# A change to a kernel

A Trainium2 kernel in Tile. Each change is traced through the code before it is run; then its result is given, and at the end why.

## The inputs

From the reference program:

~~~python
D_MODEL = 2048
BATCH = 1
SEQ = 256
DEPTH = 1
DEC_BATCH = 8
DEC_SEQ = 4
PAST_LEN = 2048
PAGE_SIZE = 128
MIX_WIDTH = D_MODEL
ATTN_WIDTH = MIX_WIDTH // 2
HG_WIDTH = MIX_WIDTH - ATTN_WIDTH
QK_DIM = 64
V_DIM = 2 * QK_DIM
ATTN_HEADS = ATTN_WIDTH // V_DIM
ATTN_KV_HEADS = ATTN_HEADS // 2
ATTN_GROUP = ATTN_HEADS // ATTN_KV_HEADS
HG_EXPAND = 128
HG_V_DIM = 128
HG_HEADS = HG_WIDTH // HG_V_DIM
HG_F_DIM = HG_HEADS * HG_EXPAND
Q_COLS = ATTN_HEADS * 2 * QK_DIM
K_COLS = ATTN_KV_HEADS * 2 * QK_DIM
V_COLS = ATTN_KV_HEADS * V_DIM
IN_COLS = Q_COLS + K_COLS + V_COLS + 2 * HG_F_DIM + 2 * HG_WIDTH
Q_BLOCK = 128
HG_CHUNK = 64
N_GROUPS = 4
EXPERTS_PER_GROUP = 4
N_EXPERTS = N_GROUPS * EXPERTS_PER_GROUP
TOP_K_INNER = 2
D_FF_EXPERT = D_MODEL // 4
NORM_EPS = 1e-6
ALIBI_MAX_BIAS = 8.0
kernel_name = "hymba_diffattn_hgrn2_hmoe_step"
~~~

The reference program's inputs, by name, type and shape:

~~~text
x_prompt: float32 [1, 256, 2048]
x_sample: float32 [8, 4, 2048]
cache_k: float32 [1, 160, 128, 4, 128]
cache_v: float32 [1, 160, 128, 4, 128]
state_hgrn: float32 [1, 8, 8, 128, 128]
page_table: int32 [8, 16]
c_prompt: float32 [1, 2048]
c_sample: float32 [8, 2048]
norm1_g: float32 [1, 2048]
norm2_g: float32 [1, 2048]
w_ada: float32 [1, 2048, 12288]
b_ada: float32 [1, 12288]
w_in: float32 [1, 2048, 6144]
q_norm_g: float32 [1, 64]
k_norm_g: float32 [1, 64]
lambda_q1: float32 [1, 64]
lambda_k1: float32 [1, 64]
lambda_q2: float32 [1, 64]
lambda_k2: float32 [1, 64]
subln_g: float32 [1, 128]
hg_lower_bound: float32 [2, 1024]
hg_norm_g: float32 [1, 128]
w_out: float32 [1, 2048, 2048]
w_router_group: float32 [1, 2048, 4]
b_router_group: float32 [1, 4]
w_router_expert: float32 [1, 4, 2048, 4]
b_router_expert: float32 [1, 4, 4]
w_exp_gate: float32 [1, 16, 2048, 512]
w_exp_up: float32 [1, 16, 2048, 512]
w_exp_down: float32 [1, 16, 512, 2048]
~~~

## The kernel

This version passes the check below. Parts that the changes do not touch are left out, as marked.

~~~python
from contextlib import ExitStack, contextmanager
from itertools import islice
import numpy as np
import concourse.bass as bass
import concourse.tile as tile
import concourse.bacc as bacc
from concourse import mybir
from concourse.bass import ds
F32 = mybir.dt.float32
F32R = mybir.dt.float32r
I32 = mybir.dt.int32
U8 = mybir.dt.uint8
AF = mybir.ActivationFunctionType
OP = mybir.AluOpType
AX = mybir.AxisListType
PSUM = bass.MemoryType.PSUM
D = 2048
KC = 16
NP_TOK = 256
NS_TOK = 32
NT = NP_TOK + NS_TOK
# ... lines 22 to 28 left out
LEVELS = (64, 32, 16, 8, 4, 2, 1)
# ... lines 30 to 55 left out
M3 = 8
# ... lines 57 to 60 left out
def _tables():
# ... lines 62 to 96 left out
    def level(h, q):
        same = (p[:, None] // (2 * h)) == (q // (2 * h))
        return same & (p[:, None] % (2 * h) < h) & (q % (2 * h) >= h)
    every, own = p[None, :], p[:, None] // 32 * 32 + np.arange(32)[None, :]
    ms = [level(64, every), level(32, every), level(2, every), level(1, every), np.eye(128, dtype=bool)]
    ms += [level(h, own) for h in LEVELS[2:]] + [p[:, None] == own]
    return cols, cst, np.ascontiguousarray(np.concatenate(ms, 1).astype(np.float32))
COLS, CST, CMASK = _tables()
def weave(*streams):
    live = [[g, n, 0] for g, n in streams if n]
    while live:
        s = min(live, key=lambda x: x[2] / x[1])
        try:
            next(s[0])
            s[2] += 1
        except StopIteration:
            live.remove(s)
class Step:
    def __init__(self, tc, io):
        self.tc, self.nc, self.io = tc, tc.nc, io
        self.flip = 0
# ... lines 118 to 123 stand in the diff
    def c(self, name, rows=128):
        a, b = COLS[name]
        return self.cst[0:rows, a:b]
    def mm(self, out, lhsT, rhs, start, stop):
        return self.queued(self.nc.tensor.matmul(out, lhsT=lhsT, rhs=rhs, start=start, stop=stop))
    def tr(self, out, in_):
        n = in_.shape[0]
        return self.queued(self.nc.tensor.transpose(out, in_, self.ident[0:n, 0:n]))
    def queued(self, m):
# ... lines 133 to 145 stand in the diff
        yield
        self.visiting = None
    def copy(self, out, in_):
        self.flip ^= 1
        if self.flip:
            self.nc.scalar.copy(out, in_)
        else:
            self.nc.vector.tensor_copy(out, in_)
    def slab(self, kind, shape):
        if kind == "exp" and self.once:
            ring, tag = self.once.pop()
# ... lines 157 to 162 left out
    def load(self, kind, dst, src):
        getattr(self.nc, QUEUE[kind]).dma_start(dst, src)
# ... lines 165 to 176 left out
    def misc(self, name):
        return self.bank("misc", name)
# ... lines 179 to 184 left out
    def start(self, const, small):
        nc, io = self.nc, self.io
        self.first = small
# ... lines 188 to 193 left out
        self.cmask = const.tile([128, CMASK.shape[1]], U8, name="cmask")
# ... lines 195 to 211 left out
        nc, io, small = self.nc, self.io, self.first
# ... lines 213 to 243 left out
        nc, io, small = self.nc, self.io, self.first
# ... lines 245 to 267 left out
        nc, io = self.nc, self.io
# ... lines 269 to 289 left out
        self.hT = self.mix.tile([128, KC, NT], F32, tag="mixT", name="hT")
# ... lines 291 to 316 left out
        row = self.mod.tile([128, 256], F32, name="row01", tag="row")
# ... lines 318 to 343 left out
    def ada(self, g):
        nc = self.nc
        row = self.mod.tile([128, 512], F32, name=f"mrow{g}", tag="row3" if g == 3 else "row")
        self.mrow[g] = row
        pm = self.bank("pm", "pm")
        for k in range(KC):
# ... lines 350 to 354 left out
            def products(h):
                for j in range(4):
                    self.mm(pm[32 * j:32 * j + 32, 256 * h:256 * h + 256], self.cT[:, k, :],
                            ws[h][:, 256 * j:256 * j + 256], k == 0 and h == 1, False)
# ... lines 359 to 368 left out
        if g < 5:
# ... lines 370 to 374 left out
            src = p.rearrange("p (h c j r) -> p h c j r", h=2, c=2, j=4)[:, :, :, :, 0:9]
# ... lines 376 to 383 left out
    def modulated(self):
        self.mt[0], self.mt[1] = (self.first.tile([128, KC, 9], F32, name=f"mt{g}") for g in range(2))
        hi, lo = (self.parts.tile([128, KC, NT], F32R, name=n) for n in ("hhi", "hlo"))
        hs = self.soon.tile([128, KC, NS_TOK], F32, name="hs")
        return hi, lo, hs
    def modulate(self, q, src):
# ... lines 390 to 392 left out
        hi, lo, hs = src
        ks = slice(q * 4, q * 4 + 4)
        for kc in range(q * 4, q * 4 + 4):
# ... lines 396 to 398 left out
            else:
                nc.vector.tensor_scalar(v, v, a[:, kc, 0:1], b[:, kc, 0:1], op0=OP.mult, op1=OP.add)
        v = h[:, ks, 256:288].rearrange("p k (b t) -> p k b t", t=4)
        w = hs[:, ks, :].rearrange("p k (b t) -> p k b t", t=4)
        bc = lambda m: m[:, ks, 1:9][:, :, :, None].to_broadcast([128, 4, 8, 4])
# ... lines 404 to 406 left out
        self.split(h[:, ks, :], hi[:, ks, :], lo[:, ks, :])
    def split(self, x, hi, lo):
        with self.tc.high_priority(offset=PRIO):
            self.nc.scalar.copy(hi, x)
            self.nc.vector.tensor_sub(lo, x, hi.bitcast(F32))
# ... lines 412 to 418 stand in the diff
        self.split(w.rearrange("p a b -> p (a b)"), hi, lo)
        return hi, lo
    def by_tokens(self, wname, blk, src, done):
        hi, lo, hs = src
        ps = {}
        def make(s):
# ... lines 425 to 429 left out
            def prep():
# ... lines 431 to 433 left out
                for k in range(2):
                    kc = s * 2 + k
                    for j in range(4):
                        self.mm(ps[2][32 * j:32 * j + 32, 0:128], hs[:, kc, :], w[:, k, j * 128:(j + 1) * 128],
# ... lines 438 to 455 left out
    def by_features(self, wname, blk, src, done):
        hi, lo = src[0:2]
# ... lines 458 to 462 left out
        def make(hs, s, ps):
# ... lines 464 to 471 left out
            def main():
                if s == 0:
                    ps.extend([self.acc("pf0"), self.acc("pf1")])
                for j in range(2):
                    for k in range(4):
                        kc = s * 4 + k
                        c0 = k * 256 + j * 128
                        self.mm3(ps[j][:, 0:NT], [x[:, c0:c0 + 128] for x in box["p"]],
                                 [hi[:, kc, :], lo[:, kc, :]], kc == 0, kc == KC - 1)
                    if s == 3:
                        after(done, hs * 2 + j, ps[j][:, 0:NT])
            return fetch, prep, main
        return [make(hs, s, ps) for hs, ps in ((0, []), (1, [])) for s in range(4)]
    def run(self, jobs, stops=()):
        nf = np_ = 0
        for i, (_, _, main) in enumerate(jobs):
            lim = min([x for x in stops if x > i] + [len(jobs)])
            while nf < min(i + 1 + AHEAD_JOBS, len(jobs)):
                jobs[nf][0]()
                nf += 1
            while np_ < min(i + 1 + AHEAD_PREP, lim):
# ... lines 493 to 498 stand in the diff
    def head_norm(self, x, n, out):
        nc = self.nc
        sq = self.wk.tile([128, 512], F32, tag="sq", name="sq")
# ... lines 502 to 504 left out
        nc.vector.tensor_reduce(ss[:, 0:n], sq[:, 0:n * 64].rearrange("p (g d) -> p g d", d=64), axis=AX.X, op=OP.add)
# ... lines 506 to 508 left out
    def got_k(self, p0, p1, p2):
        nc, io = self.nc, self.io
# ... lines 511 to 513 left out
        for i, p in enumerate((p0, p1)):
# ... lines 515 to 526 left out
        flat = kn[:, 0:2, :].rearrange("p g d -> p (g d)")
# ... lines 528 to 533 left out
        nc, io = self.nc, self.io
# ... lines 535 to 544 left out
    def got_q(self, blk):
        def done(j, p):
# ... lines 547 to 600 left out
    def prompt_attention(self, kv, qT, r, s):
        nc = self.nc
        dist = self.c("dist")
        for i in range(2):
            nk = 128 * (i + 1)
            L = self.wk.tile([128, 2, 2, 256], F32, tag="L", name="L", bufs=2)
# ... lines 607 to 638 left out
            po = self.misc("po")
# ... lines 640 to 644 left out
            on = self.wk.tile([128, 2, 128], F32, tag="on", name="on", bufs=1)
# ... lines 646 to 660 left out
    def got_f(self, half):
        def done(j, p):
# ... lines 663 to 668 left out
            nc.vector.tensor_scalar(self.hk[:, j, :], self.lf[:, j, :], self.noml[:, h:h + 1], self.oml[:, h:h + 1],
                                    op0=OP.mult, op1=OP.add)
            if j % 2:
                for q in (j - 1, j):
                    h = half * 4 + q
                    nc.scalar.activation(self.lf[:, q, :], self.lf[:, q, :], AF.Ln, bias=self.lb[:, h:h + 1],
                                         scale=self.oml[:, h:h + 1])
                for q in (j - 1, j):
                    for c in range(2):
                        v = self.lf[:, q, c * 128:(c + 1) * 128]
                        nc.vector.tensor_tensor_scan(v, self.ones, v, 0.0, op0=OP.mult, op1=OP.add)
# ... lines 680 to 682 left out
        return done
    def got_hq(self, half):
        def done(j, p):
            nc = self.nc
            if j == 0:
                self.hq = self.hga.tile([128, 4, NT], F32, name="hq", tag="hq")
# ... lines 689 to 697 stand in the diff
        v = lambda a: a.rearrange("p a (m z h) -> p a m z h", z=2, h=h)
        X, G_, K_, Q_ = v(x), v(G), v(k), v(q)
        hd, m = X.shape[1], X.shape[2]
        for a in range(hd):
            ref = G_[:, a, :, 0, h - 1:h].to_broadcast([128, m, h])
            nc.vector.tensor_sub(X[:, a, :, 0, :], ref, G_[:, a, :, 0, :])
            nc.vector.tensor_sub(X[:, a, :, 1, :], G_[:, a, :, 1, :], ref)
        nc.scalar.activation(x, x, AF.Exp)
        for a in range(hd):
            nc.vector.tensor_mul(X[:, a, :, 0, :], X[:, a, :, 0, :], K_[:, a, :, 0, :])
            nc.vector.tensor_mul(X[:, a, :, 1, :], X[:, a, :, 1, :], Q_[:, a, :, 1, :])
    def intra(self, half, pr):
        nc = self.nc
        if pr == 0:
            self.AT = [None, None, None]
            self.qG = self.hg.tile([128, 4, 160], F32, name="qG", tag="qG")
            self.kd = self.hg.tile([128, 2, 4, 128], F32, name="kd", tag="kd")
            self.eg = self.hg.tile([128, 4, 2], F32, name="eg", tag="eg")
        hs = slice(pr * 2, pr * 2 + 2)
        G, k, q = (a[:, hs, 0:256] for a in (self.lf, self.hk, self.hq))
        A = self.hg.tile([128, 2, 2, 128], F32, name="A", tag="A", bufs=2)
        nc.gpsimd.memset(A, 0.0)
        self.AT[pr] = A
# ... lines 721 to 732 stand in the diff
                    if h > 16:
                        cs = slice(c * 128, (c + 1) * 128)
                        self.mm(p[:, o * 128:(o + 1) * 128], l[:, a, cs], r[:, a, cs], True, True)
                        continue
                    for j in range(4):
                        cs = slice(c * 128 + j * 32, c * 128 + j * 32 + 32)
                        self.mm(p[32 * j:32 * j + 32, o * 32:(o + 1) * 32], l[:, a, cs], r[:, a, cs], True, True)
            if h > 16:
                nc.vector.copy_predicated(flat, self.cmask[:, i * 128:(i + 1) * 128][:, None, :].to_broadcast([128, 4, 128]),
                                          p.rearrange("p (a t) -> p a t", a=4))
# ... lines 743 to 748 stand in the diff
        e = self.hg.tile([128, 2, 256], F32, name="X", tag="X", bufs=2)
        for a in range(2):
            Gc = G[:, a, :].rearrange("p (c t) -> p c t", c=2)
            nc.vector.tensor_sub(e[:, a, :].rearrange("p (c t) -> p c t", c=2),
# ... lines 753 to 758 stand in the diff
                self.tr(p[:, (a * 2 + c) * 128:(a * 2 + c + 1) * 128], e[:, a, c * 128:(c + 1) * 128])
        self.copy(self.kd[:, :, hs, :].rearrange("p c a k -> p a c k"), p.rearrange("p (a c k) -> p a c k", a=2, c=2))
        nc.scalar.activation(self.qG[:, hs, 0:128], G[:, :, 128:256], AF.Exp)
        nc.vector.tensor_mul(self.qG[:, hs, 0:128], self.qG[:, hs, 0:128], q[:, :, 128:256])
        nc.scalar.activation(self.eg[:, hs, :], G[:, :, 127::128], AF.Exp)
    def intra_sample(self, half):
        nc = self.nc
        G, k, q = (a[:, :, 256:288] for a in (self.lf, self.hk, self.hq))
        A = self.hg.tile([128, 128], F32, name="As", tag="As")
        nc.gpsimd.memset(A, 0.0)
        self.As = A
        kk = self.hg.tile([128, 4, 32], F32, name="ks", tag="ks")
        qq = self.hg.tile([128, 4, 32], F32, name="qs", tag="qs")
# ... lines 772 to 786 stand in the diff
            nc.vector.tensor_sub(e[:, a, :].rearrange("p (b t) -> p b t", t=4),
# ... lines 788 to 793 stand in the diff
        self.copy(self.kds, p[:, 0:128])
        nc.scalar.activation(self.qG[:, :, 128:160], G, AF.Exp)
        nc.vector.tensor_mul(self.qG[:, :, 128:160], self.qG[:, :, 128:160], q)
        self.egs = self.hg.tile([128, 8, 4], F32, name="egs", tag="egs")
        nc.scalar.activation(self.egs.rearrange("p b h -> p h b"), Gb[:, :, :, 3], AF.Exp)
    def got_hi(self, half):
        def done(j, p):
            nc, io = self.nc, self.io
            if j == 0:
                self.hi = self.hg.tile([128, 1152], F32, name="hi", tag="hi")
                self.his = self.hg.tile([128, 4, 32], F32, name="his", tag="his")
            hi = self.hi
            if j % 2 == 0:
                self.hiT = self.hg.tile([128, 2, 256], F32, name="hiT", tag="X", bufs=2)
            self.copy(self.hiT[:, j % 2, :], p[:, 0:256])
# ... lines 809 to 849 stand in the diff
            ring, tag, bufs = ((self.hg, "st", STB), (self.cc, "kTc", KTB))[half and s < 2]
            st = ring.tile([128, 2, 4, 128], F32, tag=tag, name="st", bufs=bufs)
            for b in range(2):
                self.nc.sync.dma_start(st[:, b], self.io["state_hgrn"][0, s * 2 + b, half * 4:half * 4 + 4]
                                       .rearrange("h k v -> k h v"))
            self.states.append(st)
            yield
    def with_states(self, half, jobs):
        fetch, prep, main = jobs[0]
        def first():
            fetch()
# ... lines 861 to 903 stand in the diff
        w = n * 32
        g = self.mixT[:, 8 + half * 4:12 + half * 4, t0:t0 + w]
        self.nc.vector.scalar_tensor_tensor(g, t[:, 0:4 * w].rearrange("p (h t) -> p h t", h=4), self.hgain, g,
                                            op0=OP.mult, op1=OP.mult)
    def got_hg(self, half):
        def done(j, p):
            nc = self.nc
            g = self.mixT[:, 8 + half * 4 + j, :]
            nc.scalar.activation(g, p, AF.Tanh, scale=0.5)
            nc.vector.scalar_tensor_tensor(g, g, 1.0, p, op0=OP.add, op1=OP.mult)
        return done
    def pages(self, name, who):
        nc = self.nc
        src = self.io[name][0].rearrange("n p k d -> n p (k d)")
        n = src.shape[0]
        load = lambda q: nc.sync.value_load(self.ptab[0:1, q:q + 1], min_val=0, max_val=n - 1)
        if len(self.paged) > 1:
            with self.tc.issue_after(self.paged[-2]):
                regs = [load(q) for q in who]
# ... lines 923 to 929 left out
    def cache(self):
        nc = self.nc
        st = lambda name: self.small.tile([128, 1], F32, tag=name, name=name, bufs=3)
# ... lines 933 to 936 left out
        def new_tokens(pr):
# ... lines 938 to 942 left out
            L = self.cc.tile([128, 512], F32, tag="Lc", name="Lc", bufs=2)
# ... lines 944 to 952 left out
        def new_values(pr, L):
# ... lines 954 to 957 left out
            po = self.bank("cp", "poc")
# ... lines 959 to 968 left out
        def turned(w):
            kT = self.cc.tile([128, KV, 256], F32, tag="kTc", name="kTc", bufs=KTB)
            ts = [self.bank("ck", "pkc") for _ in range(2)]
            for k2, t in enumerate(ts):
                for k in range(2):
                    for q in range(2):
                        kk = 2 * k2 + k
# ... lines 976 to 979 left out
        def products(i, par, kT):
            pr, s = items[i]
            if par == 0:
                pls[i] = self.bank("cl", "plc")
            for h in (1, 0):
                for k in range(KV):
                    self.mm(pls[i][32 * k:32 * k + 32, h * 256:(h + 1) * 256], self.qB[:, 2 * pr + par, k, :],
                            kT[h][:, k, :], par == 0 and h == 1, par == 1 and h == 0)
        def weigh(i):
            pr, s = items[i]
            m, tot = run[pr]
            L = self.cc.tile([128, 512], F32, tag="Lc", name="Lc", bufs=2)
# ... lines 992 to 1044 left out
        pls, al, L, pT, po, wv = {}, {}, {}, {}, {}, {}
# ... lines 1046 to 1100 left out
    def router_weights(self, const):
        nc, io = self.nc, self.io
# ... lines 1103 to 1109 left out
        for i in range(20):
            src = a[0:16, i:512:4] if i < 4 else b[0:16, (i // 4 - 1) * 512 + i % 4:(i // 4) * 512:4]
# ... lines 1112 to 1117 left out
    def token_rows(self, g):
        t = self.ex.tile([128, 5, 512], F32, name=f"rows{g}")
        row = self.mrow[g]
# ... lines 1121 to 1134 left out
        self.copy(t[:, 4, :], p)
        yield t
    def mrow_at(self, k, j):
        return k % 2 * 2 + j // 2, k // 2 * 256 + j % 2 * 128
    def xs(self, i, cb):
# ... lines 1140 to 1144 left out
    def add_gated(self, ga, i, cb, p, eng):
# ... lines 1146 to 1149 left out
        x = self.xs(i, cb)
        eng.tensor_add(x, x, t[:, 0:n])
    def hs(self, i, cb):
        return self.h2[:, i * 2048 + cb * 512:i * 2048 + (cb + 1) * 512] if i < 2 else self.h2[:, 4096 + cb * 128:4224 + cb * 128]
# ... lines 1154 to 1160 stand in the diff
                for j in self.by_features("w_out", cb, src, lambda k, p, cb=cb: self.mixed(cb * 4 + k, p))]
        return self.run([jobs[i] for i in (0, 1, 2, 4, 5, 6, 3, 7)] + jobs[8:])
    def mixed(self, kc, p):
        nc = self.nc
        ga, A = self.mt[2], self.mt[4]
# ... lines 1166 to 1173 left out
        nc.vector.scalar_tensor_tensor(x, p[:, 0:256], ga[:, kc, 0:1], x, op0=OP.mult, op1=OP.add)
# ... lines 1175 to 1177 left out
        nc.scalar.activation(self.hA[:, k, :], x, AF.Copy, scale=A[:, kc, 0:1])
        nc.vector.tensor_mul(by_seq(self.hAs[:, k, :]), by_seq(xq), bc(A))
# ... lines 1180 to 1197 left out
    def residual(self, ring):
        nc, io = self.nc, self.io
# ... lines 1200 to 1232 left out
        self.h2 = self.mix.tile([128, 4608], F32, tag="mixT", name="h2")
    def by_rows(self):
        self.x = [self.ex.tile([128, 1024], F32, tag="x", name="x", bufs=4) for i in range(4)]
        self.x.append(self.ex.tile([128, 512], F32, name="x2"))
# ... lines 1237 to 1291 left out
    def route(self):
# ... lines 1293 to 1302 left out
        nc.vector.tensor_tensor(eq, lgg, mx.to_broadcast([128, 3, 4]), op=OP.is_equal)
# ... lines 1304 to 1319 left out
        flat = sel.rearrange("p i e -> p (i e)")
# ... lines 1321 to 1352 left out
    def onehot(self, pos, comb, ne, w):
# ... lines 1354 to 1359 left out
        flat = oh.rearrange("p i e w -> p i (e w)")
# ... lines 1361 to 1364 left out
        return flat, ohw.rearrange("p i e w -> p i (e w)")
    def onehot_t(self, ohw, sfx="", bufs=2):
        nc = self.nc
        p = self.misc("pohw")
        for i in range(3):
            n = 128 if i < 2 else 32
            self.tr(p[:, i * 128:i * 128 + n], ohw[0:n, i])
        ohT = self.ex.tile([128, NT], F32R, tag="ohT" + sfx, name="ohT", bufs=bufs)
        cs = self.ex.tile([128, 1], F32, tag="cs", name="cs", bufs=3)
        nc.vector.tensor_reduce(cs, p[:, 0:NT], axis=AX.X, op=OP.add)
        nc.vector.tensor_scalar(ohT, p[:, 0:NT], 0.0, None, op0=OP.is_gt)
        return ohT, cs
    def gather(self, oh, g, q):
        p = self.misc("pg")
        for k in range(4):
            kc = q * 4 + k
            o = p[:, k * 128:(k + 1) * 128]
            for i in range(2):
                c0 = i * 2048 + kc * 128
                self.mm(o, self.h2[:, c0:c0 + 128], oh[:, i, :], i == 0, False)
# ... lines 1385 to 1391 stand in the diff
    def weigh_up(self, sa, pu, cs):
        self.nc.vector.scalar_tensor_tensor(sa, sa, cs, pu, op0=OP.mult, op1=OP.mult)
    def turned(self, sa):
        p = self.misc("pht")
        for k in range(4):
            self.tr(p[:, k * 128:(k + 1) * 128], sa[:, k * 128:(k + 1) * 128])
        hT = self.ex.tile([128, 4, 128], F32, tag="hidT", name="hidT", bufs=2)
        self.copy(hT.rearrange("p k s -> p (k s)"), p)
        return hT
    def parts_y(self, py):
        hi, lo = (self.ex.tile([128, 512], F32R, tag=n, name=n, bufs=2) for n in ("yhi", "ylo"))
        self.nc.scalar.copy(hi, py)
        self.nc.vector.tensor_sub(lo, py, hi.bitcast(F32))
        return hi, lo
    def scatter(self, ys, ohT, ga, cb):
        nc = self.nc
        for i in range(2):
            p = self.misc("psc")
            for n, y in enumerate(ys):
# ... lines 1411 to 1413 left out
        own = ohT.bitcast(F32)[:, 256:288]
# ... lines 1415 to 1418 left out
    def fetches(self):
        nc, io = self.nc, self.io
        for pr in range(8):
# ... lines 1422 to 1427 left out
            for cb, n in self.down_parts(pr):
                for k in range(0, 4, 2 // n):
                    for e in (2 * pr, 2 * pr + 1):
                        w = self.slab("exp", [2, 512])
                        src = io["w_exp_down"][0, e, k * 128:(k + 2 // n) * 128, cb * 512:(cb + n) * 512]
# ... lines 1433 to 1444 left out
    def experts(self):
        nc, io = self.nc, self.io
# ... lines 1447 to 1456 left out
        def product(ps, pr, rest=None):
            for s in range(8):
                if rest and s % 2 == 0:
                    next(rest)
                ws = [self.fetch(), self.fetch()]
                for k in range(2):
                    kc = s * 2 + k
                    for e, r in enumerate(halves):
# ... lines 1465 to 1467 left out
        def scattered():
            while late:
                late.pop(0)()
        self.in_order = True
        pick(0)
        back, gates = self.by_rows(), self.token_rows(5)
        rows(0, 0, 1, 2, 3)
        T[0] = self.onehot_t(W[0])
# ... lines 1476 to 1482 stand in the diff
            ohT, cs = T[pr]
            self.weigh_up(sa, pu, cs)
            if pr < 7:
                rows(pr + 1, 0, 1, 2)
                T[pr + 1] = self.onehot_t(W[pr + 1])
            hT = self.turned(sa)
# ... lines 1489 to 1494 left out
            for cb0, n in self.down_parts(pr):
                pys = [self.acc("py") for _ in range(n)]
                for k in range(0, 4, 2 // n):
                    ws = [self.fetch(), self.fetch()]
                    for i in range(2):
                        py, kk = (pys[i], k) if n == 2 else (pys[0], k + i)
                        for e, r in enumerate(halves):
                            self.mm(py[r, :], hT[:, kk, r], ws[e][:, i, :], kk == 0, kk == 3)
# ... lines 1503 to 1516 left out
        nc, io = self.nc, self.io
# ... lines 1518 to 1523 left out
    def crowded(self, ga):
        tc, nc, io = self.tc, self.nc, self.io
        rv = nc.values_load(self.mosti[0:1, 0:1], min_val=0, max_val=NT)
        with tc.If(rv > CAP):
            e = self.ex.tile([128, 1], F32, name="ecount", tag="ecount")
            nc.vector.memset(e, 0.0)
            with tc.For_i(0, 16, 1) as ei:
                one = self.ex.tile([128, 16], F32, name="one", tag="one")
                nc.vector.tensor_scalar(one, self.c("iota")[:, 0:16], e, None, op0=OP.is_equal)
                pick = []
                for nm, src in (("pe1", self.posm), ("ce1", self.comb)):
                    t = self.ex.tile([128, 3, 16], F32, name=nm + "t", tag=nm + "t")
                    v = self.ex.tile([128, 3, 1], F32, name=nm, tag=nm)
                    nc.vector.tensor_mul(t, src, one[:, None, :].to_broadcast([128, 3, 16]))
                    nc.vector.tensor_reduce(v, t, axis=AX.X, op=OP.add)
                    pick.append(v)
                for base in (CAP, CAP + 128):
                    pos = self.ex.tile([128, 3, 1], F32, name="posb", tag="posb")
                    nc.vector.tensor_scalar(pos, pick[0], float(base), None, op0=OP.subtract)
                    oh, ohw = self.onehot(pos, pick[1], 1, 128)
                    ohT, cs = self.onehot_t(ohw, "x", 1)
                    pa, pu = self.acc("pa"), self.acc("pu")
                    for q in range(4):
                        hp = self.ex.tile([128, 4, 128], F32, tag="sa", name="hpx", bufs=1)
                        self.gather(oh, hp, q)
                        for k in range(4):
                            kc = q * 4 + k
                            for nm, ps in (("w_exp_gate", pa), ("w_exp_up", pu)):
                                w = self.de.tile([128, 512], F32, tag="hAb", name="wx", bufs=2)
# ... lines 1553 to 1559 stand in the diff
                        py = self.acc("py")
                        for k in range(4):
                            w = self.de.tile([128, 512], F32, tag="hAb", name="wx", bufs=2)
                            nc.sync.dma_start(w, io["w_exp_down"][0, ds(ei, 1), k * 128:(k + 1) * 128,
# ... lines 1564 to 1566 left out
                nc.vector.tensor_scalar(e, e, 1.0, None, op0=OP.add)
def chain(*gens):
    for g in gens:
        yield from g
def body(tc, nc, io, stop=None):
# ... lines 1572 to 1575 left out
        more = {"space": space} if space else {"side": side, "reuse_waits": "tile"}
        return tc.tile_pool(name=name, bufs=bufs, **more)
    def some(gen, n):
        return islice(gen, n), n
    with pool("const") as const, pool("ring0", bufs=R0) as r0, pool("ring1", bufs=R1) as r1, \
# ... lines 1581 to 1593 left out
        with pool("first") as s.first:
# ... lines 1595 to 1597 left out
            src = s.modulated()
            kk, vv = tok(2, s.got_k), tok(3, s.got_v)
            kv = [j for q in range(4) for j in kk[2 * q:2 * q + 2] + vv[2 * q:2 * q + 2]]
            early = s.run(kv + feat(0, s.got_q(0)) + feat(1, s.got_q(1)), (4, 8, 12))
            first = s.ada_quarter(0)
# ... lines 1603 to 1626 left out
        with pool("keep") as s.keep, pool("hga") as s.hga, pool("cc") as s.cc:
            s.use("attn")
            s.mixT = s.mix.tile([128, KC, NT], F32, tag="mixT", name="mixT")
            cache, mods = s.cache(), chain(s.ada(2), s.ada(3), s.ada(4), s.ada(5))
            with pool("att") as s.att, pool("wk") as s.wk:
                weave((early, 20), some(mods, M0))
                s.use("mid", pages=[r1] * R1 + [r2] * R2)
                weave((s.run(heads(0, "f")), 8), some(cache, C1))
            soon.close()
            with pool("hg") as s.hg:
                rest = s.run(heads(0, ORDER[0][1:]) + heads(1, ORDER[1]))
                weave(some(rest, H1), (cache, 69 - C1))
                s.use("late", ada=[r2] * R2 + [r1] * R1)
# ... lines 1640 to 1646 stand in the diff
            return
        with pool("de") as s.de, pool("ring3", bufs=R3) as r3:
            s.residual((r3, "w3"))
            weave((out, 25), some(mods, M4))
# ... lines 1651 to 1654 left out
            with pool("ex", "right") as s.ex:
                s.norm2()
                s.route()
                for _ in mods:
# ... lines 1659 to 1675 left out
    io = {n: nc.dram_tensor(n, a.shape, mybir.dt.from_np(a.dtype), kind="ExternalInput").ap() for n, a in arrays.items()}
    for n, shape in _OUTS:
        io[n] = nc.dram_tensor(n, shape, F32, kind="ExternalOutput").ap()
# ... lines 1679 to 1682 left out
~~~

## The check

Each version is built for the chip and then run in the instruction-level simulator with its race detector on. The run must end, and the outputs must be finite and agree with the reference within bounds. A version can fail by a data race, a semaphore race, a deadlock, NaN or inf, wrong values, a read of memory that it has not written, or a refusal by the build. The simulator fills memory that was never written with NaN and refuses most reads of bytes that still belong to an earlier tile. Tile gives a tile its slot at its first write; tiles of one tag take their slots in the order in which the code first writes them, while other ready work may be reordered; a deadlock over slots is found when the kernel is built. The race detector takes semaphore waits and drains, with what follows from them, as order. Queue order serves between TensorE's matmuls and transposes, except in the row-tile case below; on another engine it does not order a compute instruction's write after an earlier compute instruction's read, whatever the distance. It also counts as data races, when nothing orders them, two engines on one PSUM bank and 32-partition quadrant, reads included; two matmuls from different row tiles of one tiling mode into one bank and quadrant; and two Pool instructions in which different Q7 cores both read or both write the same 16 partitions, the cores being counted from each operand's start partition. A wait on an engine's compute instruction covers its earlier compute instructions. Most reads of SBUF or PSUM bytes last written under another tensor's name are refused, padding included.

## Change 1, to the kernel above

~~~diff
--- before.py
+++ after.py
@@ -118,6 +118,7 @@
         self.turns, self.nslab, self.nbank = {}, {}, {}
         self.pending, self.once = [], []
         self.in_order, self.visiting = False, None
+        self.behind, self.aside, self.last_main = False, ([], []), None
     def dump(self, name, ap):
         if name in self.io:
             self.nc.sync.dma_start(self.io[name], ap)
@@ -133,13 +134,25 @@
         if self.in_order:
             return self.tc.keep_in_program_order(m)
         if self.visiting:
-            first = self.visiting[0]
-            if first is None:
+            if self.visiting[0] is None:
                 self.visiting[0] = m.ins
             else:
-                self.tc.add_manual_dep(m.ins, first.name, mybir.DependencyInfo(
-                    mybir.DependencyClass.NoSync, mybir.DependencyReason.DATA), reason="visit")
+                self.put_behind(m, self.visiting[0])
+        elif self.behind:
+            self.put_behind(m, self.last_main)
         return m
+    def put_behind(self, m, first):
+        self.tc.add_manual_dep(m.ins, first.name, mybir.DependencyInfo(
+            mybir.DependencyClass.NoSync, mybir.DependencyReason.DATA), reason="queued behind")
+    def tick(self):
+        self.behind = self.last_main is not None
+        for chains in self.aside:
+            while chains and next(chains[0], self) is self:
+                chains.pop(0)
+        self.behind = False
+    def finish_aside(self):
+        while any(self.aside):
+            self.tick()
     @contextmanager
     def visit(self):
         self.visiting = [None]
@@ -412,7 +425,7 @@
     def mm3(self, out, l, r, start, stop):
         self.mm(out, l[0], r[0], start, False)
         self.mm(out, l[0], r[1], False, False)
-        self.mm(out, l[1], r[0], False, stop)
+        self.last_main = self.mm(out, l[1], r[0], False, stop).ins
     def parts_of(self, w):
         hi = self.wh.tile([128, 1024], F32R, tag="wh", name="wh", bufs=WH)
         lo = self.wh.tile([128, 1024], F32R, tag="wl", name="wl", bufs=WH)
@@ -493,6 +506,7 @@
                 jobs[np_][1]()
                 np_ += 1
             main()
+            self.tick()
             yield
             while self.pending:
                 self.pending.pop(0)()
@@ -689,9 +703,9 @@
             nc.scalar.activation(self.hq[:, j, :], p, AF.Tanh, scale=0.5)
             nc.vector.scalar_tensor_tensor(self.hq[:, j, :], self.hq[:, j, :], 1.0, p, op0=OP.add, op1=OP.mult)
             if j % 2:
-                self.intra(half, j // 2)
+                self.aside[0].append(self.intra(half, j // 2))
             if j == 3:
-                self.intra_sample(half)
+                self.aside[1].append(self.intra_sample(half))
         return done
     def level(self, x, h, n, G, k, q):
         nc = self.nc
@@ -721,12 +735,14 @@
         flat = A.rearrange("p a c t -> p (a c) t")
         near = self.hg.tile([128, 4, 32], F32, name="near", tag="Xs", bufs=2)
         nc.gpsimd.memset(near, 0.0)
-        for i, h in enumerate(LEVELS + (0,)):
+        def decayed(h):
+            if not h:
+                return k, q
+            x = self.hg.tile([128, 2, 256], F32, name="X", tag="X", bufs=2)
+            self.level(x, h, 256, G, k, q)
+            return x, x
+        def products(i, h, l, r):
             p = self.misc("pA")
-            if h:
-                x = self.hg.tile([128, 2, 256], F32, name="X", tag="X", bufs=2)
-                self.level(x, h, 256, G, k, q)
-            l, r = (x, x) if h else (k, q)
             for a in range(2):
                 for c in range(2):
                     o = a * 2 + c
@@ -743,6 +759,15 @@
             else:
                 nc.vector.copy_predicated(near, self.nmask[:, i:i + 1, :].to_broadcast([128, 4, 32]),
                                           p[:, 0:128].rearrange("p (a t) -> p a t", a=4))
+        levels = LEVELS + (0,)
+        ready = [decayed(h) for h in levels[0:2]]
+        yield
+        for i in range(0, 8, 2):
+            for n in range(2):
+                products(i + n, levels[i + n], *ready[n])
+            if i < 6:
+                ready = [decayed(h) for h in levels[i + 2:i + 4]]
+                yield
         for j in range(4):
             b = slice(32 * j, 32 * j + 32)
             nc.gpsimd.tensor_copy(flat[b, :, b], near[b])
@@ -753,6 +778,7 @@
                                  Gc[:, :, 127:128].to_broadcast([128, 2, 128]), Gc)
         nc.scalar.activation(e, e, AF.Exp)
         nc.vector.tensor_mul(e, e, k)
+        yield
         p = self.misc("pkd")
         for a in range(2):
             for c in range(2):
@@ -772,15 +798,17 @@
         nc.vector.tensor_copy(kk, k)
         nc.vector.tensor_copy(qq, q)
         flat = lambda a: a.rearrange("p h t -> p (h t)")
-        for i, h in ((2, 2), (3, 1), (4, 0)):
-            p = self.misc("pAs")
-            if h:
-                x = self.hg.tile([128, 4, 32], F32, name="Xs", tag="Xs", bufs=2)
-                self.level(x, h, 32, G, k, q)
-                self.mm(p[:, 0:128], flat(x), flat(x), True, True)
-            else:
-                self.mm(p[:, 0:128], flat(kk), flat(qq), True, True)
-            nc.vector.copy_predicated(A, self.cmask[:, i * 128:(i + 1) * 128], p[:, 0:128])
+        xs = []
+        for h in (2, 1):
+            x = self.hg.tile([128, 4, 32], F32, name="Xs", tag="Xs", bufs=2)
+            self.level(x, h, 32, G, k, q)
+            xs.append((x, x))
+        yield
+        p = self.misc("pAs")
+        for i, (l, r) in enumerate(xs + [(kk, qq)]):
+            self.mm(p[:, i * 128:(i + 1) * 128], flat(l), flat(r), True, True)
+        for i in range(3):
+            nc.vector.copy_predicated(A, self.cmask[:, (i + 2) * 128:(i + 3) * 128], p[:, i * 128:(i + 1) * 128])
         e = self.hg.tile([128, 4, 32], F32, name="Xs", tag="Xs", bufs=2)
         Gb = G.rearrange("p h (b t) -> p h b t", t=4)
         for a in range(4):
@@ -788,6 +816,7 @@
                                  Gb[:, a, :, 3:4].to_broadcast([128, 8, 4]), Gb[:, a])
         nc.scalar.activation(e, e, AF.Exp)
         nc.vector.tensor_mul(e, e, k)
+        yield
         p = self.misc("pkds")
         self.tr(p[:, 0:128], flat(e))
         self.kds = self.hg.tile([128, 128], F32, name="kds", tag="kds")
@@ -809,41 +838,121 @@
             nc.vector.tensor_copy(self.his[:, j, :], p[:, 256:288])
             if j % 2 == 0:
                 return
-            q = self.misc("phi")
-            for c in range(2):
-                for a in range(2):
-                    self.tr(q[:, (c * 2 + a) * 128:(c * 2 + a + 1) * 128], self.hiT[:, a, c * 128:(c + 1) * 128])
-            self.copy(hi[:, 0:1024].rearrange("p (c h) -> p c h", c=2)[:, :, (j - 1) * 128:(j + 1) * 128],
-                      q.rearrange("p (c h) -> p c h", c=2))
-            if j < 3:
-                return
+            self.aside[1].append(self.hi_rows(j, self.hiT))
+            if j == 3:
+                self.aside[1].append(self.outputs(half))
+        return done
+    def hi_rows(self, j, hiT):
+        hi = self.hi
+        yield
+        q = self.misc("phi")
+        for c in range(2):
+            for a in range(2):
+                self.tr(q[:, (c * 2 + a) * 128:(c * 2 + a + 1) * 128], hiT[:, a, c * 128:(c + 1) * 128])
+        self.copy(hi[:, 0:1024].rearrange("p (c h) -> p c h", c=2)[:, :, (j - 1) * 128:(j + 1) * 128],
+                  q.rearrange("p (c h) -> p c h", c=2))
+        if j == 3:
             q = self.misc("phi")
             self.tr(q[:, 0:128], self.his.rearrange("p h t -> p (h t)"))
             self.copy(hi[:, 1024:1152], q[:, 0:128])
-            col = lambda h, c=0: slice(c * 512 + h * 128, c * 512 + (h + 1) * 128)
-            po = self.misc("po0")
+            yield
+    def outputs(self, half):
+        nc, io = self.nc, self.io
+        hi = self.hi
+        col = lambda h, c=0: slice(c * 512 + h * 128, c * 512 + (h + 1) * 128)
+        po = self.misc("po0")
+        for h in range(4):
+            self.mm(po[:, col(h)], self.AT[h // 2][:, h % 2, 0, :], hi[:, col(h)], True, True)
+        on = self.normed(po, 4)
+        pS = self.misc("pS1")
+        for h in range(4):
+            self.mm(pS[:, col(h)], self.kd[:, 0, h, :], hi[:, col(h)], True, True)
+        S = self.hg.tile([128, 4, 128], F32, name="S", tag="S")
+        self.copy(S.rearrange("p h d -> p (h d)"), pS)
+        yield
+        po = self.misc("po1")
+        for h in range(4):
+            self.mm(po[:, col(h)], self.AT[h // 2][:, h % 2, 1, :], hi[:, col(h, 1)], True, False)
+            self.mm(po[:, col(h)], self.qG[:, h, 0:128], S[:, h, :], False, True)
+        self.gated(half, on, 4, 0)
+        on = self.normed(po, 4)
+        pS = self.misc("pS2")
+        for h in range(4):
+            self.mm(pS[:, col(h)], self.kd[:, 1, h, :], hi[:, col(h, 1)], True, True)
+        for h in range(4):
+            nc.vector.scalar_tensor_tensor(S[:, h, :], S[:, h, :], self.eg[:, h, 1:2], pS[:, col(h)],
+                                           op0=OP.mult, op1=OP.add)
+        nc.gpsimd.dma_start(io["new_state_prompt"][0, 0, half * 4:half * 4 + 4].rearrange("h k v -> k h v"), S)
+        yield
+        hiq = hi[:, 1024:1152]
+        self.gated(half, on, 4, 128)
+        if half:
+            yield from self.sample_out(half, hiq)
+            him = self.own_rows(hiq, 0)
+        else:
+            him = self.own_rows(hiq, 0)
+            yield
+        for s in range(4):
+            self.new_states(half, s, him)
+            if s < 3:
+                him = self.own_rows(hiq, s + 1)
+            if not half and s < 2:
+                yield from self.from_states(s + 2)
+            yield
+        if not half:
+            yield from self.sample_out(half, hiq)
+    def own(self, s):
+        return self.c("cm")[:, s * 2:s * 2 + 2][:, :, None].to_broadcast([128, 2, 128])
+    def own_rows(self, hiq, s):
+        r = self.hg.tile([128, 4, 128], F32, name="him", tag="X", bufs=2)
+        self.nc.vector.tensor_mul(r[:, 0:2], hiq[:, None, :].to_broadcast([128, 2, 128]), self.own(s))
+        return r
+    def from_states(self, *who):
+        nc = self.nc
+        for s in who:
+            if len(self.states) <= s:
+                next(self.fetching_states)
+            if s == 0:
+                self.osum = self.hg.tile([128, 128], F32, name="osum", tag="osum")
+            st = self.states[s]
+            yield
+            p = self.misc("pi")
             for h in range(4):
-                self.mm(po[:, col(h)], self.AT[h // 2][:, h % 2, 0, :], hi[:, col(h)], True, True)
-            self.o_norm(half, po, 4, 0)
-            pS = self.misc("pS1")
-            for h in range(4):
-                self.mm(pS[:, col(h)], self.kd[:, 0, h, :], hi[:, col(h)], True, True)
-            S = self.hg.tile([128, 4, 128], F32, name="S", tag="S")
-            self.copy(S.rearrange("p h d -> p (h d)"), pS)
-            po = self.misc("po1")
-            for h in range(4):
-                self.mm(po[:, col(h)], self.AT[h // 2][:, h % 2, 1, :], hi[:, col(h, 1)], True, False)
-                self.mm(po[:, col(h)], self.qG[:, h, 0:128], S[:, h, :], False, True)
-            self.o_norm(half, po, 4, 128)
-            pS = self.misc("pS2")
-            for h in range(4):
-                self.mm(pS[:, col(h)], self.kd[:, 1, h, :], hi[:, col(h, 1)], True, True)
-            for h in range(4):
-                nc.vector.scalar_tensor_tensor(S[:, h, :], S[:, h, :], self.eg[:, h, 1:2], pS[:, col(h)],
-                                               op0=OP.mult, op1=OP.add)
-            nc.gpsimd.dma_start(io["new_state_prompt"][0, 0, half * 4:half * 4 + 4].rearrange("h k v -> k h v"), S)
-            self.sample_states(half, hi[:, 1024:1152])
-        return done
+                self.mm(p[32 * h:32 * h + 32, 0:256], self.qG[:, h, 128:160], st[:, :, h, :], True, True)
+            r = self.hg.tile([128, 4, 128], F32, name="pim", tag="X", bufs=2)
+            nc.vector.tensor_mul(r[:, 0:2], p[:, 0:256].rearrange("p (b v) -> p b v", b=2), self.own(s))
+            if s:
+                nc.vector.tensor_add(r[:, 0], r[:, 0], self.osum)
+            nc.vector.tensor_add(self.osum, r[:, 0], r[:, 1])
+            for h in (0, 2):
+                v = st[:, :, h:h + 2, :]
+                nc.gpsimd.tensor_mul(v, v, self.egs[:, s * 2:s * 2 + 2, h:h + 2][:, :, :, None].to_broadcast([128, 2, 2, 128]))
+    def new_states(self, half, s, him):
+        nc = self.nc
+        st = self.states[s]
+        for h2 in (0, 2):
+            p = self.misc("pSs")
+            for h in (h2, h2 + 1):
+                q = slice(32 * h, 32 * h + 32)
+                self.mm(p[:, (h - h2) * 256:(h - h2 + 1) * 256], self.kds[q, :],
+                        him[q, 0:2].rearrange("p b v -> p (b v)"), True, True)
+            v = st[:, :, h2:h2 + 2, :]
+            nc.vector.tensor_add(v, v, p.rearrange("p (h b v) -> p b h v", h=2, b=2))
+        for b in range(2):
+            nc.gpsimd.dma_start(self.io["new_state_sample"][0, s * 2 + b, half * 4:half * 4 + 4].rearrange("h k v -> k h v"),
+                                st[:, b])
+    def sample_out(self, half, hiq):
+        nc = self.nc
+        po = self.misc("pos")
+        self.mm(po[:, 0:128], self.As, hiq, True, True)
+        nc.vector.tensor_add(self.osum, self.osum, po[:, 0:128])
+        on = self.normed(self.osum, 1)
+        yield
+        self.gated(half, on, 1, 256)
+        if half:
+            ks = slice(12, 16)
+            self.split(self.mixT[:, ks], self.mparts[0][:, ks], self.mparts[1][:, ks])
+            self.whole = True
     def fetch_states(self, half):
         self.states = []
         for s in range(4):
@@ -861,43 +970,13 @@
             self.fetching_states = self.fetch_states(half)
             for _ in islice(self.fetching_states, 4 if half else 2):
                 pass
+            self.aside[1].append(self.from_states(*range(4 if half else 2)))
         return [(first, prep, main)] + jobs[1:]
-    def sample_states(self, half, hiq):
-        nc, io = self.nc, self.io
-        hs = slice(half * 4, half * 4 + 4)
-        cm = self.c("cm")
-        o = self.hg.tile([128, 4, 128], F32, name="osum", tag="S")
-        for s in range(4):
-            if len(self.states) <= s:
-                next(self.fetching_states)
-            st = self.states[s]
-            own = cm[:, s * 2:s * 2 + 2][:, :, None].to_broadcast([128, 2, 128])
-            p = self.misc("pi")
-            for h in range(4):
-                self.mm(p[32 * h:32 * h + 32, 0:256], self.qG[:, h, 128:160], st[:, :, h, :], True, True)
-            r = self.hg.tile([128, 4, 128], F32, name="pim", tag="X", bufs=2)
-            nc.vector.tensor_mul(r[:, 0:2], p[:, 0:256].rearrange("p (b v) -> p b v", b=2), own)
-            nc.vector.tensor_add(o[:, s, :], r[:, 0, :], r[:, 1, :])
-            r = self.hg.tile([128, 4, 128], F32, name="him", tag="X", bufs=2)
-            nc.vector.tensor_mul(r[:, 0:2], hiq[:, None, :].to_broadcast([128, 2, 128]), own)
-            for h in range(4):
-                q = slice(32 * h, 32 * h + 32)
-                p = self.misc("pSs")
-                self.mm(p[:, 0:256], self.kds[q, :], r[q, 0:2].rearrange("p b v -> p (b v)"), True, True)
-                v = st[:, :, h, :]
-                nc.gpsimd.tensor_mul(v, v, self.egs[:, s * 2:s * 2 + 2, h][:, :, None].to_broadcast([128, 2, 128]))
-                nc.vector.tensor_add(v, v, p[:, 0:256].rearrange("p (b v) -> p b v", b=2))
-            for b in range(2):
-                nc.gpsimd.dma_start(io["new_state_sample"][0, s * 2 + b, hs].rearrange("h k v -> k h v"), st[:, b])
-        po = self.misc("pos")
-        self.mm(po[:, 0:128], self.As, hiq, True, True)
-        nc.vector.tensor_add(o[:, 0:2], o[:, 0:2], o[:, 2:4])
-        nc.vector.tensor_add(o[:, 0], o[:, 0], o[:, 1])
-        nc.vector.tensor_add(o[:, 0], o[:, 0], po[:, 0:128])
-        self.o_norm(half, o[:, 0, :], 1, 256)
-    def o_norm(self, half, po, n, t0):
+    def normed(self, po, n):
         on = self.hg.tile([128, 4, 128], F32, name="on", tag="X", bufs=2)
         self.group_norm(po, n, on, 4 * EPS)
+        return on
+    def gated(self, half, on, n, t0):
         t = self.misc("pgt")
         for h in range(n):
             self.tr(t[:, h * 128:(h + 1) * 128], on[:, h, :])
@@ -1154,7 +1233,8 @@
     def out_proj(self):
         nc = self.nc
         src = [self.parts.tile([128, KC, NT], F32R, tag=t, name=n) for t, n in (("hhi", "mhi"), ("hlo", "mlo"))]
-        for q in range(4):
+        self.mparts, self.whole = src, False
+        for q in range(3):
             ks = slice(q * 4, q * 4 + 4)
             self.split(self.mixT[:, ks], src[0][:, ks], src[1][:, ks])
         jobs = [j for cb in range(4)
@@ -1385,7 +1465,7 @@
             self.mm(o, self.h2[:, 4096 + q * 128:4096 + (q + 1) * 128], oh[:, 3 + k, :], False, True)
         self.nc.vector.tensor_add(g, p.rearrange("p (k s) -> p k s", k=4),
                                   self.mt[3][:, q * 4:q * 4 + 4, 0:1].to_broadcast([128, 4, 128]))
-    def gated(self, pa):
+    def silu(self, pa):
         sa = self.ex.tile([128, 512], F32, tag="sa", name="sa", bufs=1)
         self.nc.scalar.activation(sa, pa, AF.Silu)
         return sa
@@ -1476,7 +1556,7 @@
         for pr in range(8):
             pa, pu = self.acc("pa"), self.acc("pu")
             product(pa, pr)
-            sa = self.gated(pa)
+            sa = self.silu(pa)
             if pr < 7:
                 pick(pr + 1)
             product(pu, pr, back if pr == 0 else None)
@@ -1553,7 +1633,7 @@
                                 nc.sync.dma_start(w, io[nm][0, ds(ei, 1), kc * 128:(kc + 1) * 128, :]
                                                   .rearrange("o p c -> p (o c)"))
                                 self.mm(ps, hp[:, k, :], w, kc == 0, kc == KC - 1)
-                    sa = self.gated(pa)
+                    sa = self.silu(pa)
                     self.weigh_up(sa, pu, cs)
                     hT = self.turned(sa)
                     for cb in range(4):
@@ -1640,7 +1720,10 @@
                 weave((rest, 56 - H1), some(mods, M2))
                 out = s.out_proj()
                 s.use("out")
-                weave(some(out, 7), some(mods, M3))
+                weave(some(out, 6), some(mods, M3 * 6 // 7))
+                assert s.whole
+                weave(some(out, 1), some(mods, M3 - M3 * 6 // 7))
+                s.finish_aside()
         s.dump("d_mixT", s.mixT)
         if stop == "B":
             held.close()
~~~

### Trace

1. Hunks in order.
- `__init__`: new state `behind`, `aside` (two lists of generators), `last_main`.
- `queued`/`put_behind`/`tick`/`finish_aside`: TensorE instructions issued inside `tick` get a NoSync edge behind `last_main`.
- `mm3` records `last_main`. `run` calls `tick()` after each `main()`.
- `got_hq` queues `intra` on `aside[0]`, `intra_sample` on `aside[1]`.
- `intra`: two tag-`X` tiles (bufs=2) are made ahead per stage, with yields; `misc` banks `pA`, `pkd`.
- `intra_sample`: both `Xs` tiles first (bufs=2), three products into one bank `pAs`, columns 0:384.
- `got_hi` splits into `hi_rows`, `outputs`, `own_rows`, `from_states`, `new_states`, `sample_out`; new tag `osum`; `pSs` now takes two matmuls.
- `with_states` queues `from_states`; `o_norm` becomes `normed` plus `gated`.
- `out_proj` splits only `q` 0..2; `ks = 12:16` moves into `sample_out`.
- The expert `gated` is renamed `silu` at three places; `body` adds `assert s.whole` and `finish_aside`.

2. `tick`. `while chains and next(chains[0], self) is self` advances each list by one yield; a finished generator is popped and the next one runs in the same tick. `aside[0]` goes before `aside[1]`. The edges point at an instruction traced earlier, so they follow program order and form no cycle by themselves.

3. `new_states`, bank `pSs`. Old code:
`for h in range(4): q = slice(32 * h, 32 * h + 32); p = self.misc("pSs")`, one PSUM tile per `h`.
New code: `p = self.misc("pSs")` once per `h2`, then
`self.mm(p[:, (h - h2) * 256:(h - h2 + 1) * 256], self.kds[q, :], him[q, 0:2]..., True, True)`.
Trips for `s = 0`:
- `h2=0, h=0`: operands on partitions 0:32, output partitions 0:128, columns 0:256.
- `h2=0, h=1`: operands on partitions 32:64, output partitions 0:128, columns 256:512 of the same `p`.
- `h2=2, h=2`: operands 64:96, columns 0:256 of a new `p`.
- `h2=2, h=3`: operands 96:128, columns 256:512 of that `p`.
`p.rearrange("p (h b v) -> p b h v", h=2, b=2)` covers 2·2·128 = 512 fp32, which is 2 KiB, one bank.

4. Are the two matmuls of one `h2` different row tiles? The Trainium skill, "TensorE: Matmul & The Clock Gate", states that the row of the tile position comes from the partition where `lhsT` and `rhs` start in SBUF, and that K=32 slices at `32i:32i+32` land in distinct row groups and run concurrently. So `h=0` is row tile 0 and `h=1` is row tile 32, both with K=32, M=128, the same tiling mode. Both write all four quadrants of one bank. The Trainium skill, "PSUM — Partial Sum Buffer", states that different row tiles cannot access one bank at the same time, that software has to synchronise them, and that disjoint columns of one bank and quadrant still collide.

5. What orders the pair? They are neighbours on the TensorE queue with no instruction of another engine between them in the dataflow. They write disjoint columns, and `kds` and `him` are only read. `put_behind` adds `NoSync` edges, and those point at `last_main`, not at the sibling matmul. Tile gives these two TensorE instructions queue order only, and the check does not accept queue order across row tiles of one tiling mode that write one bank and quadrant. In the old code each row tile had its own tile, and two live tiles never share a bank; a reused bank came after the VectorE `tensor_add` that read it. The VectorE read now comes only after both matmuls. The pair is unordered on every schedule, first at `half=0, s=0, h2=0`, eight times per half. This is a PSUM bank conflict.

6. Other TensorE packings. `pi`: outputs at `p[32 * h:32 * h + 32, 0:256]`, operands on all 128 partitions, so column tiles in separate quadrants. `pAs`: three K=128 matmuls with `start=True` on disjoint columns; clearing the bits leaves the data, and nothing accumulates. `po1`: for each `h` the start matmul and its accumulating partner are adjacent in the code. An interleaved main matmul uses `acc` banks. The mask index `(i + 2)` gives 2, 3, 4 for h = 2, 1, 0, matching the old tuples.

7. Can tag `X` (two slots) deadlock at build? In `intra`, stage 0 writes x64, x32; stage 1 reads both in `products(0)`, `products(1)` and writes x16, x8; the last stage has `ready = [x1, (k, q)]`, then `e`. Any other `X` tile written in the gap after stage 0 or stage 1 needs a slot held by a tile whose readers come later in the code. Those readers are `products`, which need `misc` banks and `A`. If `from_states` ran in the gap after stage 0, `pi` would be written, then `r` (tag `X`) would wait for x64 to be released by `products(0)`, which needs another `misc` bank. With two or more `misc` banks that resolves, given reordering of ready work. `hiT` in `got_hi` holds an `acc` bank until it gets a slot; the aside matmuls sit behind `last_main`, which is a matmul already traced. The bank counts, `ORDER` and `after` are left out, so no cycle follows from the printed lines, and none is excluded.

8. Tag `Xs` (two slots). `near` of `intra(pr=1)` is written at stage 0 and read at its last stage, four ticks later. `intra_sample` writes two `Xs` tiles in one tick, the tick before that `near` is written, while `near` of `intra(pr=0)` has a slot, so the second waits for a release. The first x is read by the `pAs` matmul `i=0`, which does not need the second x; it completes and frees its slot, holding `pAs` meanwhile. The second x takes the slot that `near` of `intra(pr=0)` frees. `e` follows after the second product. `near` drains as long as one more `misc` bank serves `pA`. This closes if `misc` has a spare bank.

9. Late producers. `from_states` reads `self.qG[:, h, 128:160]` and `self.egs`, written in the last stage of `intra_sample`; it sits in the same list, so the order is the order of appending. `qG` itself is allocated in `intra(pr=0)` stage 0, before that. `outputs` reads `AT`, `kd`, `eg` from `aside[0]`, which needs six ticks per `pr`; whether enough ticks pass depends on `ORDER`, which is left out. `osum` is written at `s == 0` by `tensor_add(self.osum, r[:, 0], r[:, 1])` before any read; for half 0, states 2 and 3 are added after `new_states(0)`, `new_states(1)` and before `sample_out`. The decay multiply precedes the add into `st` in both halves.

10. `out_proj`. `mparts[...][:, 12:16]` is written in `sample_out` for half 1. With `s` = 0, 1, 2 for jobs 0, 1, 2, 4, 5, 6, the first six jobs read `kc` 0..11 only; job 3 reads 12..15 after `assert s.whole`. The assert is set by ticks counted in lines left out; six extra ticks are supplied. `q=2` reads `mixT[:, 8:12]`, which needs half 0 finished by then, a full half of jobs earlier.

11. Pool multiplies. `v` and the `egs` operand both start at partition 0 over 128 partitions, so each core keeps its own 16. The rename to `silu` removes the clash with the new `gated`.

12. Weighing. A slot deadlock or a failed assert at build would come first, but neither follows from the printed lines. The `pSs` conflict of steps 3 to 5 is certain on every schedule once the kernel runs. The forecast is a build that succeeds and a race report on two row-tile matmuls writing one `pSs` bank in `new_states`.

Verdict before the run: it fails with a data race (chance of passing: 8 in 100).

### Result

The version failed with a data race.

~~~text
PsumBankConflict: PSUM bank conflict (core 0): PE WRITE(pSs_7930) and the earlier PE WRITE(pSs_7930) both use PSUM bank 1, partitions 0-31, and nothing orders them: the earlier instruction is PE instruction #3678 and engine PE is only synchronized with PE instructions through #3625. PSUM collision: two Tensor Engine matmuls from different row tiles (stationary operands at SBUF partitions 0 and 32, tiling mode 32x128) write the same PSUM bank quadrant (partitions 0-127 and 0-127) without ordering. The PE array runs different row tiles of one tiling mode concurrently; on trn2 this is NRT error 1004 (PSUM_COLLISION) at 4 or more fp32 columns per matmul and silently wrong sums at 1-2 columns.
Prior Instruction I-7931 :  PE Matmult out=[dt.float32@pSs_7930_set:[[512, 128], [1, 256]]] in=[dt.float32@him_7811_set:[[512, 32], [1, 256]], dt.float32@kds_5408_set:[[128, 32], [1, 128]]] start_tensor_calc=True stop_tensor_calc=True tile_size=(32, 128) tile_position=(0, 0) 
Current Instruction I-7932 :  PE Matmult out=[dt.float32@pSs_7930_set+256:[[512, 128], [1, 256]]] in=[dt.float32@him_7811_set+16384:[[512, 32], [1, 256]], dt.float32@kds_5408_set+4096:[[128, 32], [1, 128]]] start_tensor_calc=True stop_tensor_calc=True tile_size=(32, 128) tile_position=(32, 0)  update:S[PE_49]+=3
~~~

## Trying a fix

Steps 3 to 5 found it: I-7931 at tile_position (0, 0) and I-7932 at (32, 0) are the h = 0 and h = 1 products of `new_states`, both in pSs_7930, bank 1. Each row tile needs its own `pSs` tile; no other printed product slices its operands' partitions this way.

~~~diff
--- before.py
+++ after.py
@@ -931,12 +931,10 @@
         nc = self.nc
         st = self.states[s]
-        for h2 in (0, 2):
+        for h in range(4):
+            q = slice(32 * h, 32 * h + 32)
             p = self.misc("pSs")
-            for h in (h2, h2 + 1):
-                q = slice(32 * h, 32 * h + 32)
-                self.mm(p[:, (h - h2) * 256:(h - h2 + 1) * 256], self.kds[q, :],
-                        him[q, 0:2].rearrange("p b v -> p (b v)"), True, True)
-            v = st[:, :, h2:h2 + 2, :]
-            nc.vector.tensor_add(v, v, p.rearrange("p (h b v) -> p b h v", h=2, b=2))
+            self.mm(p[:, 0:256], self.kds[q, :], him[q, 0:2].rearrange("p b v -> p (b v)"), True, True)
+            v = st[:, :, h, :]
+            nc.vector.tensor_add(v, v, p[:, 0:256].rearrange("p (b v) -> p b v", b=2))
         for b in range(2):
             nc.gpsimd.dma_start(self.io["new_state_sample"][0, s * 2 + b, half * 4:half * 4 + 4].rearrange("h k v -> k h v"),
~~~

Each row tile now writes its own live PSUM tile, and a reused bank waits for the VectorE add that read it, as before the change. `misc` serves four tiles per call instead of two, which shifts bank turns and could expose a slot deadlock. Values of the deferred chains, such as `self.qG` and `self.states` replaced by half 1, were not reached by the first run's report. Passing is still more likely than not. Chance of passing: 73 in 100.

The patched version passed the check.

The run confirms the cure: with one `pSs` tile per product the same check passes (the patched version was not run on a chip). The forecast's risks, a slot deadlock in `misc` and wrong values in the deferred chains, did not show; both rested on left-out lines. The patch gives up the paired bank and its single add over two heads, and keeps the rest of the change.

## Why change 1 failed

The rule stands in the Trainium skill, "PSUM — Partial Sum Buffer": different row tiles may not use one bank at once, and software must synchronise them. At 4 or more fp32 columns per matmul error 1004 is raised on trn2; these write 256, so a chip would be expected to raise it too where the two overlap in time (not run on a chip). Before the change, `p = self.misc("pSs")` inside the `h` loop protected these lines.

The trace in hindsight. Steps 3 to 5 decided it. The count of eight pairs per half holds (4 values of `s` times 2 of `h2`).

Step 7 is right about stages 0 and 1 (x64, x32, then x16, x8) but wrong to put `ready = [x1, (k, q)]` and `e` in the last stage, and step 8 is wrong that `near` is read at the last stage. With its five yields `intra` has six stages: the fourth makes x1, the fifth runs the last two `products`, reads `near` and makes `e`, and the sixth takes the `pkd` bank. Step 7 also names only `products` as the readers that free an `X` slot of `intra`: `e` is read by the transposes into `pkd`. The "four ticks later" of step 8 holds, and none of these slips touches the verdict.

Steps 7 to 10 rested in part on left-out lines (`misc` bank count, `ORDER`, `after`). The first run reached the simulator, so no slot deadlock was found at build and `assert s.whole` held. The patched version keeps the printed lines of those steps and passed, so the check found no second fault in them.

To carry over. When a change packs several matmuls into one PSUM tile, compare the start partitions of their SBUF operands: if they differ, as with `self.kds[q, :]` for `q = slice(32 * h, 32 * h + 32)`, they are different row tiles, and disjoint columns of one bank and quadrant do not separate them. Row tiles of one tiling mode that would write one bank and quadrant need separate PSUM tiles, or a wait or an explicit drain that orders them.
